# A change to a kernel

A Trainium2 kernel in Tile. Each change is traced through the code before it is run; then its result is given, and at the end why.

## The inputs

From the reference program:

~~~python
D_MODEL = 1024
BATCH = 1
SEQ = 512
DEPTH = 1
DEC_BATCH = 1
DEC_SEQ = 32
PAST_LEN = 512
CHUNK = 64
D_MIX = D_MODEL
RET_WIDTH = D_MIX // 2
RET_HEADS = 4
RET_DK = RET_WIDTH // RET_HEADS
RET_DV = RET_WIDTH // RET_HEADS
RET_ROPE_BASE = 10000.0
ATT_WIDTH = D_MIX - RET_WIDTH
ATT_HEADS = 8
ATT_DH = ATT_WIDTH // ATT_HEADS
ATT_ROT = ATT_DH // 4
IDX_HEADS = 8
IDX_DH = 64
IDX_ROT = IDX_DH // 4
TOPK_MAX = 256
ROPE_THETA = 500000.0
Q_BLOCK = 128
D_FF = 2816
LN_EPS = 1e-5
ALPHA = (2.0 * DEPTH) ** 0.25
BETA = (8.0 * DEPTH) ** -0.25
NEG = -1e30
IN_SIZES = (RET_WIDTH, RET_WIDTH, RET_HEADS * RET_DV, RET_HEADS * RET_DV,
            ATT_WIDTH, ATT_WIDTH, ATT_WIDTH, IDX_HEADS * IDX_DH, IDX_DH, IDX_HEADS)
IN_BETA = (1.0, 1.0, BETA, 1.0, 1.0, 1.0, BETA, 1.0, 1.0, 1.0)
D_IN = sum(IN_SIZES)
kernel_name = "hybrid_retention_dsa_streaming_encoder_step"
F32 = jnp.float32
_drawn_inputs = setup_inputs
def setup_inputs(seed: int = 0) -> dict:
    key = jax.random.key(seed)
    ks = jax.random.split(key, 32)
    nrm = jax.random.normal
    d_in_scale = jnp.asarray(np.concatenate([np.full((s,), b, np.float32) for s, b in zip(IN_SIZES, IN_BETA)]))
    return {
        'x_prompt': nrm(ks[0], (BATCH, SEQ, D_MODEL), F32),
        'x_sample': nrm(ks[1], (DEC_BATCH, DEC_SEQ, D_MODEL), F32),
        'c_prompt': nrm(ks[2], (BATCH, D_MODEL), F32),
        'c_sample': nrm(ks[3], (DEC_BATCH, D_MODEL), F32),
        'cache_k': nrm(ks[4], (DEPTH, DEC_BATCH, PAST_LEN, ATT_HEADS, ATT_DH), F32),
        'cache_v': nrm(ks[5], (DEPTH, DEC_BATCH, PAST_LEN, ATT_HEADS, ATT_DH), F32),
        'cache_idx_k': nrm(ks[6], (DEPTH, DEC_BATCH, PAST_LEN, IDX_DH), F32),
        'state_ret': nrm(ks[7], (DEPTH, DEC_BATCH, RET_HEADS, RET_DK, RET_DV), F32),
        'w_cond': nrm(ks[8], (DEPTH, D_MODEL, 9 * D_MODEL), F32) * (0.1 * D_MODEL ** -0.5),
        'b_cond': nrm(ks[9], (DEPTH, 9 * D_MODEL), F32) * 0.01,
        'ffn1_w_gate': nrm(ks[10], (DEPTH, D_MODEL, D_FF), F32) * D_MODEL ** -0.5,
        'ffn1_w_up': nrm(ks[11], (DEPTH, D_MODEL, D_FF), F32) * D_MODEL ** -0.5,
        'ffn1_w_down': nrm(ks[12], (DEPTH, D_FF, D_MODEL), F32) * (BETA * D_FF ** -0.5),
        'ln1_g': 1.0 + 0.02 * nrm(ks[13], (DEPTH, D_MODEL), F32),
        'ln1_b': 0.02 * nrm(ks[14], (DEPTH, D_MODEL), F32),
        'w_in': nrm(ks[15], (DEPTH, D_MODEL, D_IN), F32) * (D_MODEL ** -0.5) * d_in_scale,
        'w_out': nrm(ks[16], (DEPTH, D_MIX, D_MODEL), F32) * (BETA * D_MIX ** -0.5),
        'ln2_g': 1.0 + 0.02 * nrm(ks[17], (DEPTH, D_MODEL), F32),
        'ln2_b': 0.02 * nrm(ks[18], (DEPTH, D_MODEL), F32),
        'ffn2_w_gate': nrm(ks[19], (DEPTH, D_MODEL, D_FF), F32) * D_MODEL ** -0.5,
        'ffn2_w_up': nrm(ks[20], (DEPTH, D_MODEL, D_FF), F32) * D_MODEL ** -0.5,
        'ffn2_w_down': nrm(ks[21], (DEPTH, D_FF, D_MODEL), F32) * (BETA * D_FF ** -0.5),
        'ln3_g': 1.0 + 0.02 * nrm(ks[22], (DEPTH, D_MODEL), F32),
        'ln3_b': 0.02 * nrm(ks[23], (DEPTH, D_MODEL), F32),
    }
def setup_inputs(seed=0):
    import zlib
    import numpy as np
    out = dict(_drawn_inputs(seed))
    spreads = {}
    factors = {'ln2_g': 2.846, 'ln2_b': 2.875, 'ln3_g': 2.819, 'ln3_b': 2.91}
    for name, (base, spread) in spreads.items():
        noise = np.random.default_rng([zlib.crc32(name.encode()), seed]).standard_normal(out[name].shape)
        drawn = base * np.exp(spread * noise) if base else spread * noise
        out[name] = __import__('jax').numpy.asarray(drawn.astype(out[name].dtype))
    for name, factor in factors.items():
        out[name] = (out[name] * factor).astype(out[name].dtype)
    return out
~~~

## The kernel

This version passes the check below.

~~~python
import math
from contextlib import ExitStack
import numpy as np
import concourse.bass as bass
import concourse.tile as tile
from concourse import mybir
from concourse._compat import with_exitstack
F32 = mybir.dt.float32
FR = mybir.dt.float32r
I32 = mybir.dt.int32
AF = mybir.ActivationFunctionType
ALU = mybir.AluOpType
NOSYNC = mybir.DependencyInfo(mybir.DependencyClass.NoSync, mybir.DependencyReason.DATA)
P = 128
D = 1024
ND = D // P
TP = 512
TS = 32
T = TP + TS
HT = T // 2
FF = 2816
NF = FF // P
ALPHA = 2.0 ** 0.25
EPS = 1e-5
NEG = -1e30
MARK = -3.4e38
GAM = [1.0 - 2.0 ** (-5.0 - h) for h in range(4)]
HALVES = ((0, HT), (HT, T))
SEGS = ((((0, HT), 0),), (((HT, TP), 0), ((TP, T), 1)))
DOWN_G = ((0, 8), (8, 15), (15, 22))
@with_exitstack
def encoder_layer_kernel(ctx, tc, xT, cT, wc1, w_cond, b_condT, lnp, w_gu1, w_dn1, w_in, w_out, w_gu2, w_dn2,
                         ckT, cv, cikT, s0, cmat, ropes, dec, csm,
                         yT, akT, avT, ikT, st_p, st_s):
    nc = tc.nc
    ctx.enter_context(nc.allow_low_precision("operands are split exactly into two float32r parts"))
    const = ctx.enter_context(tc.tile_pool(name="const", bufs=1))
    up = ctx.enter_context(tc.tile_pool(name="up", bufs=34))
    wr = ctx.enter_context(tc.tile_pool(name="wr", bufs=3))
    wh = ctx.enter_context(tc.tile_pool(name="wh", bufs=4))
    sp = ctx.enter_context(tc.tile_pool(name="sp", bufs=4))
    sm = ctx.enter_context(tc.tile_pool(name="sm", bufs=4))
    pp = ctx.enter_context(tc.tile_pool(name="pp", bufs=4, space=bass.MemoryType.PSUM))
    def unit(name, dt=F32):
        return up.tile([P, 2, T], dt, name=name, tag="u")
    def scr(name, shape=None, dt=F32):
        return sp.tile(shape or [P, T], dt, name=name, tag="s", bufs=3)
    def half_scr(name, shape=None):
        return sp.tile(shape or [P, HT], F32, name=name, tag="t", bufs=4)
    def bank(tag, name):
        return pp.tile([P, 512], F32, name=name, tag=tag, bufs=dict(a=3, l=2, t=2, o=1)[tag])
    last = {}
    def ordered(kind, r):
        if kind in last:
            tc.add_manual_dep(r.ins, last[kind], NOSYNC, reason="order of issue")
        last[kind] = r.ins.name
    def load(*a):
        ordered("load", nc.sync.dma_start(*a))
    def mm(*a, **kw):
        ordered("pe", nc.tensor.matmul(*a, **kw))
    def turned(*a):
        ordered("pe", nc.tensor.transpose(*a))
    jobs = []
    flags = set()
    now = [0]
    def resume(job, base):
        n = next(job, None)
        if n is not None:
            jobs.append((base + n, job))
    def spawn(job):
        resume(job, now[0] + 1)
    def tick():
        now[0] += 1
        due = [j for t, j in jobs if t <= now[0]]
        jobs[:] = [x for x in jobs if x[0] > now[0]]
        for job in due:
            resume(job, now[0])
    c_sb = const.tile([P, ND, 2], F32, name="c_sb")
    load(c_sb, cT)
    cm = const.tile([P, 2 * P + 32], F32, name="cm")
    load(cm, cmat)
    ident, ones, e0 = cm[:, 0:P], cm[:, P:2 * P], cm[:, 2 * P:]
    bc = const.tile([P, 72], F32, name="bc")
    load(bc, b_condT)
    modT = const.tile([P, 2, 72], F32, name="modT")
    lp = const.tile([P, 6, ND], F32, name="lp")
    load(lp, lnp)
    cz = const.tile([P, ND, 32], F32, name="cz")
    nc.vector.memset(cz, 0.0)
    ct = const.tile([P, ND, 2], F32, name="ct")
    nc.scalar.activation(ct, c_sb, AF.Tanh, scale=0.5)
    nc.vector.tensor_scalar(ct, ct, 0.5, 0.5, op0=ALU.mult, op1=ALU.add)
    nc.vector.tensor_mul(cz[:, :, 0:2], ct, c_sb)
    def mod(r, m):
        return modT[:, r, 8 * m:8 * m + 8]
    def fetch_w(src, n, name):
        raw = wr.tile([P, ND, P], F32, name=f"wr_{name}", tag="wr")
        load(raw[:, :n, :], src)
        return raw
    def load_w(src, n, name, lo_eng=None, pool=None):
        return split_w(fetch_w(src, n, name), n, name, lo_eng, pool=pool)
    def split_w(raw, n, name, lo_eng=None, pin=False, pool=None):
        if pool is None:
            hl = wh.tile([P, 2, ND, P], FR, name=f"wh_{name}", tag="wh")
            hi, lo = hl[:, 0], hl[:, 1]
        else:
            hi, lo = (pool.tile([P, ND, P], FR, name=f"wu_{name}", tag="u") for _ in range(2))
        c = nc.scalar.copy(hi[:, :n, :], raw[:, :n, :])
        if pin:
            tc.keep_in_program_order(c)
        (lo_eng or nc.gpsimd).tensor_tensor(lo[:, :n, :], raw[:, :n, :], hi[:, :n, :].bitcast(F32), op=ALU.subtract)
        return hi, lo
    def mm3(ps, hl, k, act, a, b, start, stop):
        hi, lo = hl
        mm(ps, hi[:, k, :], act[:, 0, a:b], start=start, stop=False)
        mm(ps, hi[:, k, :], act[:, 1, a:b], start=False, stop=False)
        mm(ps, lo[:, k, :], act[:, 0, a:b], start=False, stop=stop)
    def new_h(name):
        return [unit(f"{name}{d}", FR) for d in range(ND)]
    def load_gu(w_gu, f):
        return [load_w(w_gu[f, which], ND, f"gu{which}") for which in range(2)]
    def k_outer(accs, act, i, step=2):
        a, b = HALVES[i]
        for k in range(ND):
            for hl, ps in accs:
                mm3(ps, hl, k, act[k], a, b, k == 0, k == ND - 1)
            if k % step == step - 1:
                tick()
    def ffn_mm(st, h, which, i):
        hls, banks = st
        a, b = HALVES[i]
        ps = bank("a" if which == 0 else "lt"[i], f"gu{which}_{i}")[:, :HT]
        for k in range(ND):
            mm3(ps, hls[which], k, h[k], a, b, k == 0, k == ND - 1)
        banks[which, i] = ps
        tick()
    def ffn_act(st, hid, i):
        a, b = HALVES[i]
        pg, pu = st[1][0, i], st[1][1, i]
        t = half_scr("tnh")
        nc.scalar.activation(t, pg, AF.Tanh, scale=0.5)
        nc.vector.scalar_tensor_tensor(t, t, 1.0, pg, op0=ALU.add, op1=ALU.mult)
        nc.vector.tensor_tensor(t, t, pu, op=ALU.mult)
        nc.scalar.copy(hid[:, 0, a:b], t)
        nc.vector.tensor_tensor(hid[:, 1, a:b], t, hid[:, 0, a:b].bitcast(F32), op=ALU.subtract)
    def ffn_up(w_gu, h, hid, f):
        st = load_gu(w_gu, f), {}
        for which in range(2):
            for i in range(2):
                ffn_mm(st, h, which, i)
        for i in range(2):
            ffn_act(st, hid, i)
    def xv(xr, d):
        return xr[d // 2][:, d % 2, :]
    def proj_residual(wsrc, grans, act, xr, coef, order, finish, need=()):
        last = grans[-1][1] - 1
        hls, banks, left = {}, {}, {}
        Q = scr("Q", [P, 2, HT])
        S = scr("S", [P, 2, HT])
        def shift(i):
            a, b = HALVES[i]
            p = half_scr("shs")
            nc.vector.tensor_add(p, xv(xr, 0)[:, a:b], xv(xr, 1)[:, a:b])
            nc.vector.tensor_add(p, p, xv(xr, 2)[:, a:b])
            pr = sp.tile([P, HT], FR, name="shr", tag="t", bufs=4)
            nc.vector.tensor_tensor(pr, p, xv(xr, 3)[:, a:b], op=ALU.add)
            yield 1
            pc = bank("t", "shp")
            mm(pc[:, :HT], onesr, pr, start=True, stop=True)
            c = half_scr("shc")
            nc.scalar.copy(c, pc[:, :HT])
            cb = c.unsqueeze(1).to_broadcast([P, 2, HT])
            for j in range(4):
                nc.vector.tensor_tensor(xr[j][:, :, a:b], xr[j][:, :, a:b], cb, op=ALU.subtract)
            for j in range(2):
                for e in range(2):
                    xe = xr[j][:, e, a:b]
                    if j + e == 0:
                        nc.scalar.activation(Q[:, i], xe, AF.Square)
                    else:
                        t = half_scr("sq")
                        nc.scalar.activation(t, xe, AF.Square)
                        nc.vector.tensor_add(Q[:, i], Q[:, i], t)
            nc.vector.tensor_add(S[:, i], xr[0][:, 0, a:b], xr[0][:, 1, a:b])
            nc.vector.tensor_add(S[:, i], S[:, i], xr[1][:, 0, a:b])
            nc.vector.tensor_add(S[:, i], S[:, i], xr[1][:, 1, a:b])
            for d in waiting[i]:
                gather(d, i)
            waiting[i] = None
        waiting = [[], []]
        def gather(d, i):
            a, b = HALVES[i]
            x = xv(xr, d)
            t = half_scr("sq")
            nc.scalar.activation(t, x[:, a:b], AF.Square)
            nc.vector.tensor_add(S[:, i], S[:, i], x[:, a:b])
            nc.vector.tensor_add(Q[:, i], Q[:, i], t)
        for d, k0, k1, i in order:
            if (d, k0) not in hls:
                g0, g1 = next(g for g in grans if g[0] <= k0 < g[1])
                hl = load_w(wsrc[d][:, g0:g1, :], g1 - g0, "dn", pool=up if len(grans) == 1 and d > 3 else None)
                hls.update({(d, k): (hl, k - g0) for k in range(g0, g1)})
            if (d, i) not in banks:
                banks[d, i] = bank("al"[i], f"dn{i}")
            a, b = HALVES[i]
            while i and not flags.issuperset(need):
                tick()
            ps = banks[d, i]
            for k in range(k0, k1):
                hl, e = hls[d, k]
                mm3(ps[:, :HT], hl, e, act[k], a, b, k == 0, k == last)
            if k1 - 1 < last:
                tick()
                continue
            x = xv(xr, d)
            for (sa, sb), r in SEGS[i]:
                nc.vector.scalar_tensor_tensor(x[:, sa:sb], ps[:, sa - a:sb - a], coef[r][:, d:d + 1], x[:, sa:sb],
                                               op0=ALU.mult, op1=ALU.add)
            if d == 3:
                spawn(shift(i))
            if d > 3:
                if waiting[i] is None:
                    gather(d, i)
                else:
                    waiting[i].append(d)
            if d == 7:
                spawn(finish(i, S, Q))
            tick()
    def ln_half(xr, S, Q, i):
        a, b = HALVES[i]
        pm = bank("t", "pm")
        mm(pm[:, :HT], ones, S[:, i], start=True, stop=True)
        pv = bank("t", "pv")
        mm(pv[:, :HT], ones, Q[:, i], start=True, stop=True)
        v, z = half_scr("lnv"), half_scr("lnz")
        y = sp.tile([P, HT], F32, name="lny", tag="rs", bufs=2)
        nc.scalar.activation(z, pm[:, :HT], AF.Square)
        nc.vector.scalar_tensor_tensor(v, pv[:, :HT], EPS, z, op0=ALU.add, op1=ALU.subtract)
        rsqrt(v, y, z)
        m = half_scr("lnm")
        nc.scalar.copy(m, pm[:, :HT])
        mean = m.unsqueeze(1).to_broadcast([P, 2, HT])
        for j in range(4):
            nc.gpsimd.tensor_tensor(xr[j][:, :, a:b], xr[j][:, :, a:b], mean, op=ALU.subtract)
        return y
    def rsqrt(v, y, z):
        yi = y.bitcast(I32)
        nc.vector.tensor_scalar(yi, v.bitcast(I32), 1, None, op0=ALU.logical_shift_right)
        nc.vector.tensor_scalar(yi, yi, -1, 0x5F3759DF, op0=ALU.mult, op1=ALU.add)
        for _ in range(3):
            nc.vector.scalar_tensor_tensor(z, y, -0.5, y, op0=ALU.mult, op1=ALU.mult)
            nc.vector.tensor_tensor(z, z, v, op=ALU.mult)
            nc.vector.scalar_tensor_tensor(y, z, 1.5, y, op0=ALU.add, op1=ALU.mult)
    def ln_to_h(xr, G, B, name):
        hn = new_h(name)
        rs = [None, None]
        def finish(i, S, Q):
            yield 1
            rs[i] = ln_half(xr, S, Q, i)
            a0 = HALVES[i][0]
            for d in range(ND):
                x, h = xv(xr, d), hn[d]
                t = half_scr("ht")
                for (a, b), r in SEGS[i]:
                    u = t[:, a - a0:b - a0]
                    nc.vector.scalar_tensor_tensor(u, x[:, a:b], G[r][:, d:d + 1], rs[i][:, a - a0:b - a0],
                                                   op0=ALU.mult, op1=ALU.mult)
                    nc.scalar.activation(h[:, 0, a:b], u, AF.Identity, bias=B[r][:, d:d + 1])
                    nc.vector.scalar_tensor_tensor(h[:, 1, a:b], u, B[r][:, d:d + 1], h[:, 0, a:b].bitcast(F32),
                                                   op0=ALU.add, op1=ALU.subtract)
        return hn, rs, finish
    def residual_next(xr, rs, al):
        for j in range(4):
            for i, (a, b) in enumerate(HALVES):
                rb = rs[i].unsqueeze(1).to_broadcast([P, 2, HT])
                nc.gpsimd.tensor_tensor(xr[j][:, :, a:b], xr[j][:, :, a:b], rb, op=ALU.mult)
            for d in (2 * j, 2 * j + 1):
                nc.scalar.activation(xv(xr, d), xv(xr, d), AF.Identity, bias=al[1][:, d:d + 1],
                                     scale=al[0][:, d:d + 1])
    def small(name):
        return const.tile([P, ND], F32, name=name)
    def mod_consts(n, msh, msc, lg, lb):
        G, B = [], []
        for r in range(2):
            g, bb = small(f"G{n}{r}"), small(f"B{n}{r}")
            nc.vector.tensor_scalar(g, mod(r, msc), 1.0, None, op0=ALU.add)
            nc.vector.tensor_mul(bb, g, lb)
            nc.vector.tensor_add(bb, bb, mod(r, msh))
            nc.vector.tensor_mul(g, g, lg)
            G.append(g)
            B.append(bb)
        return G, B
    def gate_coef(n, m, c):
        out = []
        for r in range(2):
            g = small(f"C{n}{r}")
            nc.vector.tensor_scalar(g, mod(r, m), c, c, op0=ALU.mult, op1=ALU.add)
            out.append(g)
        return out
    def alpha_ln(n, lg, lb):
        ag, ab = small(f"ag{n}"), small(f"ab{n}")
        nc.vector.tensor_scalar(ag, lg, ALPHA, None, op0=ALU.mult)
        nc.vector.tensor_scalar(ab, lb, ALPHA, None, op0=ALU.mult)
        return ag, ab
    xr = [unit(f"xr{j}") for j in range(4)]
    h = new_h("h1_")
    g1 = const.tile([P, 2, ND], F32, name="g1")
    sts = [([None, None], {}) for _ in range(2)]
    ACC = ((0, 0, 0, "a"), (0, 0, 1, "a"), (0, 1, 0, "a"), (0, 1, 1, "o"), (1, 0, 0, "t"), (1, 0, 1, "t"))
    done = [0] * len(ACC)
    def catch_up(n, top):
        f, which, i, tag = ACC[n]
        hls, banks = sts[f]
        a, b = HALVES[i]
        if top > done[n] and done[n] == 0:
            banks[which, i] = bank(tag, "gu_e")[:, :HT]
        while done[n] < top:
            k = done[n]
            mm3(banks[which, i], hls[which], k, h[k], a, b, k == 0, k == ND - 1)
            done[n] += 1
    wcs, raws = [], []
    for d in range(ND):
        for q in range(2):
            wcs.append(up.tile([P, 4, 256], F32, name="wc1", tag="u"))
            load(wcs[-1], wc1[d, q])
        if d % 2 == 0:
            load(xr[d // 2], xT[d:d + 2].rearrange("d p t -> p d t"))
        if d in (0, 1, 2, 5):
            raws.append(fetch_w(w_gu1[len(raws) // 2, len(raws) % 2], ND, "gu_e"))
    for d in range(ND):
        pc = bank("l", "c1")
        for q in range(2):
            w = wcs[2 * d + q]
            for k in range(4):
                for e in range(2):
                    j = 2 * (k % 2) + e
                    mm(pc[32 * j:32 * j + 32, 0:P], cz[:, 4 * q + k, :], w[:, k, P * e:P * e + P],
                                     start=(q == 0 and k < 2), stop=(q == 1 and k > 1), tile_position=(0, 32 * j),
                                     skip_group_check=True)
        if d in (0, 1, 2, 5):
            n = min(d, 3)
            sts[n // 2][0][n % 2] = split_w(raws[n], ND, "gu_e", nc.vector if n in (1, 2) else None, True)
        me = half_scr("me", [P, P])
        nc.scalar.copy(me, pc[:, 0:P])
        turned(pc[:, P:2 * P], me, ident)
        v = pc[:, P:2 * P].rearrange("p (k e z) -> p k e z", k=2, z=32)
        m = modT[:, :, 0:16].rearrange("p r (e x) -> p e r x", e=2)[:, :, :, d]
        bb = bc[:, 0:16].rearrange("p (e x) -> p e x", e=2)[:, :, d:d + 1].to_broadcast([P, 2, 2])
        nc.vector.tensor_tensor(m, v[:, 0, :, 0:2], bb, op=ALU.add)
        nc.vector.tensor_tensor(m, v[:, 1, :, 0:2], m, op=ALU.add)
        nc.vector.tensor_scalar(g1[:, :, d:d + 1], modT[:, :, 8 + d:9 + d], 1.0, None, op0=ALU.add)
        x = xv(xr, d)
        for i in range(2):
            for (a, b), r in SEGS[i]:
                sc, sh = g1[:, r, d:d + 1], modT[:, r, d:d + 1]
                nc.scalar.activation(h[d][:, 0, a:b], x[:, a:b], AF.Identity, bias=sh, scale=sc)
                f = half_scr("hf")[:, :b - a]
                nc.vector.tensor_scalar(f, x[:, a:b], sc, sh, op0=ALU.mult, op1=ALU.add)
                nc.vector.tensor_tensor(h[d][:, 1, a:b], f, h[d][:, 0, a:b].bitcast(F32), op=ALU.subtract)
        for n in range(len(ACC)):
            catch_up(n, d - n // 2)
    for top in (ND - 1, ND):
        for n in range(len(ACC)):
            catch_up(n, top)
    onesr = const.tile([P, P], FR, name="onesr")
    nc.vector.tensor_scalar(onesr, ones, 2.0, None, op0=ALU.mult)
    def cond_done(m, acc):
        yield 3
        pc = bank("o", "cc")
        for j in range(2):
            for r in range(2):
                g = 2 * j + r
                mm(pc[32 * g:32 * g + 32, :], e0, acc[r][:, 512 * j:512 * j + 512], start=True,
                   stop=True, tile_position=(0, 32 * g), skip_group_check=True)
        me = scr("mec", [P, 512])
        nc.scalar.copy(me, pc)
        yield 1
        pt = bank("t", "cct")
        for t in range(4):
            turned(pt[:, t * P:(t + 1) * P], me[:, t * P:(t + 1) * P], ident)
        v = pt.rearrange("p (t j r z) -> p r j t z", t=4, j=2, z=32)[:, :, :, :, 0]
        for r in range(2):
            nc.vector.tensor_tensor(modT[:, r, 8 * m:8 * m + 8].rearrange("p (j t) -> p j t", t=4), v[:, r],
                                    bc[:, 8 * m:8 * m + 8].rearrange("p (j t) -> p j t", t=4), op=ALU.add)
    def cond():
        for m in range(2, 9):
            acc = [up.tile([P, 1024], F32, name=f"ca{m}_{r}", tag="u") for r in range(2)]
            for d in range(ND):
                w = up.tile([P, 1024], F32, name=f"wc{m}_{d}", tag="u")
                load(w, w_cond[d * P:(d + 1) * P, 1024 * m:1024 * m + 1024])
                for r in range(2):
                    c = cz[:, d, r:r + 1]
                    if d == 0:
                        nc.vector.tensor_scalar(acc[r], w, c, None, op0=ALU.mult)
                    else:
                        nc.vector.scalar_tensor_tensor(acc[r], w, c, acc[r], op0=ALU.mult, op1=ALU.add)
                yield 1
            spawn(cond_done(m, acc))
    hid = []
    for f in range(NF):
        hid.append(unit("hid", FR))
        if f < 2:
            if f == 1:
                for i in range(2):
                    ffn_mm(sts[1], h, 1, i)
            for i in range(2):
                ffn_act(sts[f], hid[f], i)
        else:
            ffn_up(w_gu1, h, hid[f], f)
        if f == 1:
            for j in range(4):
                nc.gpsimd.tensor_scalar(xr[j], xr[j], ALPHA, 0.0, op0=ALU.mult, op1=ALU.add)
            spawn(cond())
    C1 = gate_coef(1, 2, 0.25)
    al1 = alpha_ln(1, lp[:, 0, :], lp[:, 1, :])
    al2 = alpha_ln(2, lp[:, 2, :], lp[:, 3, :])
    G2, B2 = mod_consts(2, 3, 4, lp[:, 0, :], lp[:, 1, :])
    DN = [(d, *g, i) for d in range(6) for g in DOWN_G for i in range(2)]
    DN += [(6, 0, 8, 0), (6, 0, 8, 1), (6, 8, 15, 0), (6, 8, 15, 1), (6, 15, 22, 0)]
    DN += [(7, *g, 0) for g in DOWN_G] + [(6, 15, 22, 1)] + [(7, *g, 1) for g in DOWN_G]
    h, rs, fin = ln_to_h(xr, G2, B2, "h2_")
    proj_residual(w_dn1, DOWN_G, hid, xr, C1, DN, fin)
    C2 = gate_coef(2, 5, 1.0)
    C3 = gate_coef(3, 8, 0.25)
    G3, B3 = mod_consts(3, 6, 7, lp[:, 2, :], lp[:, 3, :])
    xd = nc.dram_tensor("x_spill", [4, P, 2 * T], F32, kind="Internal").ap()
    def project(c, evac):
        hl = load_w(w_in[c], ND, "in")
        for i, (a, b) in enumerate(HALVES):
            ps = bank("a", "in")[:, :HT]
            for k in range(ND):
                mm3(ps, hl, k, h[k], a, b, k == 0, k == ND - 1)
            evac(ps, a, b)
            tick()
    SWAP = list(range(32))
    for q_ in range(8):
        SWAP[q_], SWAP[q_ + 8] = q_ + 8, q_
    def taken(name):
        zs = unit(name)
        def evac(ps, a, b):
            nc.scalar.copy(zs[:, 0, a:b], ps)
        return zs, evac
    def rope_partial(zs, out):
        z, sw = zs[:, 0, :], zs[:, 1, :]
        nc.vector.stream_shuffle(sw, z, SWAP)
        nc.gpsimd.tensor_mul(sw, sw, tabA[:, 1, :])
        nc.vector.tensor_mul(out, z, tabA[:, 0, :])
        nc.vector.tensor_add(out, out, sw)
    def project_partial(c, out):
        zs, evac = taken("zs")
        project(c, evac)
        rope_partial(zs, out)
    def project_full(c, out):
        sw = scr("sw")
        def evac(ps, a, b):
            nc.scalar.copy(sw[0:64, a:b], ps[64:128])
            nc.scalar.copy(sw[64:128, a:b], ps[0:64])
            nc.vector.tensor_mul(out[:, a:b], ps, tabR[:, 0, a:b])
        project(c, evac)
        nc.gpsimd.tensor_mul(sw, sw, tabR[:, 1, :])
        nc.vector.tensor_add(out, out, sw)
    def other(s):
        return slice(64 - 64 * s, 128 - 64 * s)
    def own(s):
        return slice(64 * s, 64 * s + 64)
    def stack(dst, src, s):
        nc.scalar.copy(dst[own(s)], src[own(s)])
        nc.vector.tensor_tensor(dst[other(s)], src[own(s)], dst[own(s)].bitcast(F32), op=ALU.subtract)
    def spread(hi, lo, src, s):
        nc.scalar.copy(hi[own(s)], src[own(s)])
        nc.scalar.copy(hi[other(s)], src[own(s)])
        nc.gpsimd.tensor_tensor(lo[own(s)], src[own(s)], hi[own(s)].bitcast(F32), op=ALU.subtract)
        nc.vector.tensor_tensor(lo[other(s)], src[own(s)], hi[own(s)].bitcast(F32), op=ALU.subtract)
    hls = [load_w(w_in[c], ND, "in", nc.gpsimd if c else nc.vector, up) for c in range(4)]
    misc = unit("misc")
    cs = misc[:, 0, 0:276]
    load(cs, csm)
    gk = cs[:, 0:16]
    gks = cs[:, 16:20]
    gq = cs[:, 20:148]
    sel = cs[:, 148:276]
    iqz = misc[:, 0, 288:544]
    nc.gpsimd.memset(iqz, 0.0)
    cik = misc[:, 1, 0:512]
    load(cik, cikT)
    tabA, tabR = unit("tabA"), unit("tabR")
    load(tabA, ropes[0])
    ix = unit("ix")
    ikd = ix[:, 0, :]
    zss, evs = zip(*[taken("zs") for _ in range(4)])
    for i, (a, b) in enumerate(HALVES):
        for c0 in (0, 2):
            accs = [(hls[c], bank(("aaao", "llaa")[i][c], "in")[:, :HT]) for c in (c0, c0 + 1)]
            k_outer(accs, h, i, 4)
            for c, (_, ps) in zip((c0, c0 + 1), accs):
                evs[c](ps, a, b)
    z = zss[0][:, 0, :]
    rope_partial(zss[0], ikd)
    iw = ix[:, 1, 0:32].rearrange("p (t f) -> p t f", t=4)
    iws = ix[:, 1, 32:34]
    ISC = (8.0 ** -0.5) * (64.0 ** -0.5)
    nc.sync.dma_start(ikT, ikd[0:64, :])
    nc.scalar.copy(ikd[64:128, TP:T], ikd[0:64, TP:T])
    iks = unit("iks", FR)
    spread(iks[:, 0, 0:TP], iks[:, 1, 0:TP], ikd[:, 0:TP], 0)
    def head_weights():
        yield 0
        piw = bank("t", "piw")
        for t in range(4):
            turned(piw[:, t * P:(t + 1) * P], z[:, t * P:(t + 1) * P], ident)
        nc.vector.tensor_scalar(iw, piw.rearrange("p (t f) -> p t f", t=4)[:, :, 64:72], ISC, None, op0=ALU.mult)
        piw = bank("t", "piws")
        turned(piw[0:32, 0:P], z[:, TP:T], ident)
        for hh in range(8):
            j = hh % 4
            nc.vector.tensor_scalar(iws[32 * j:32 * j + 32, hh // 4:hh // 4 + 1], piw[0:32, 64 + hh:65 + hh], ISC,
                                    None, op0=ALU.mult)
    spawn(head_weights())
    iq = []
    def index_query(c, zs):
        q = scr("iqf")
        rope_partial(zs, q)
        st = unit("iqs", FR)
        for s in range(2):
            hh = 2 * c + s
            stack(st[:, s, 0:TP], q[:, 0:TP], s)
            nc.gpsimd.tensor_copy(iqz[own(s), 32 * hh:32 * hh + 32], q[own(s), TP:T])
        iq.append(st)
    for c in range(3):
        index_query(c, zss[c + 1])
    zs4, ev4 = taken("zs")
    project(4, ev4)
    index_query(3, zs4)
    wk = [unit("wk0"), unit("wk1")]
    wkv = wk[1].rearrange("p a t -> p (a t)")
    work = {0: wkv[:, 896:1024], 1: wk[0][:, 1, 0:256], 2: wkv[:, 0:384], 3: wkv[:, 384:896],
            's': wk[0][:, 0, :]}
    def indexer():
        nc.vector.memset(work[0], 0.0)
        nc.vector.memset(work[0][0:64, 64:128], NEG)
        flags.add(("mask", 0))
        yield 2
        for t in range(1, 4):
            L = P * (t + 1)
            acc = work[t]
            for hh in range(8):
                ps = bank("l", "isc")
                lq = iq[hh // 2][:, hh % 2, t * P:(t + 1) * P]
                mm(ps[:, :L], lq, iks[:, 0, 0:L], start=True, stop=False)
                mm(ps[:, :L], lq, iks[:, 1, 0:L], start=False, stop=True)
                rl = scr("rl")
                nc.scalar.activation(rl[:, :L], ps[:, :L], AF.Relu)
                if hh == 0:
                    nc.vector.tensor_scalar(acc, rl[:, :L], iw[:, t, hh:hh + 1], None, op0=ALU.mult)
                else:
                    nc.vector.scalar_tensor_tensor(acc, rl[:, :L], iw[:, t, hh:hh + 1], acc, op0=ALU.mult,
                                                   op1=ALU.add)
                if hh % 2:
                    yield 1
            nc.vector.memset(acc[0:64, L - 64:L], NEG)
            flags.add(("score", t))
            if t == 1:
                spawn(topk())
        psA, psB = bank("a", "iss"), bank("o", "iss2")
        for g in range(2):
            ps, p2 = bank("l", "isg"), bank("l", "isg2")
            lq = iqz[:, 128 * g:128 * g + 128]
            mm(ps, lq, cik, start=True, stop=True)
            mm(p2[:, 0:32], lq, ikd[:, TP:T], start=True, stop=True)
            rl = scr("rls")
            nc.vector.tensor_scalar(rl[:, 0:512], ps, 0.0, iws[:, g:g + 1], op0=ALU.max, op1=ALU.mult)
            nc.vector.tensor_scalar(rl[:, 512:544], p2[:, 0:32], 0.0, iws[:, g:g + 1], op0=ALU.max, op1=ALU.mult)
            yield 1
            mm(psA, sel, rl[:, 0:512], start=(g == 0), stop=(g == 1))
            mm(psB[:, 0:32], sel, rl[:, 512:544], start=(g == 0), stop=(g == 1))
        nc.scalar.copy(work['s'][:, 0:512], psA)
        nc.scalar.copy(work['s'][:, 512:544], psB[:, 0:32])
        flags.add(("score", 's'))
    def topk():
        for t, rate in ((1, 4), (2, 3), (3, 2), ('s', 2)):
            while ("score", t) not in flags:
                yield 1
            w = work[t]
            for n in range(17 if t == 's' else 16):
                m8 = sm.tile([P, 8], F32, name="m8", tag="m8")
                nc.vector.max(m8, w)
                nc.vector.match_replace(w, in_to_replace=m8, in_values=w, imm_value=MARK)
                if n % rate == rate - 1:
                    yield 1
            nc.vector.tensor_scalar(w, w, -3.3e38, NEG, op0=ALU.is_gt, op1=ALU.mult)
            if t != 's':
                L = P * (t + 1)
                nc.vector.memset(w[0:64, L - 64:L], NEG)
            flags.add(("mask", t))
    spawn(indexer())
    def spill():
        yield 8
        residual_next(xr, rs, al1)
        for j in range(4):
            nc.sync.dma_start(xd[j], xr[j].rearrange("p a t -> p (a t)"))
    spawn(spill())
    def value_chunk(w, V, vsm, out, flag):
        z = scr("vz")
        def evac(ps, a, b):
            nc.scalar.copy(z[:, a:b], ps)
        def turn():
            yield 1
            pt = bank("t", "vt")
            for t in range(4):
                turned(pt[:, t * P:(t + 1) * P], z[:, t * P:(t + 1) * P], ident)
            nc.scalar.copy(V, pt)
            pt = bank("t", "vts")
            turned(pt[0:32, 0:P], z[:, TP:T], ident)
            nc.vector.tensor_copy(vsm, pt[0:32, 0:P])
            yield 1
            flags.add(flag)
        project(w, evac)
        if out is not None:
            nc.sync.dma_start(out, z)
        spawn(turn())
    def wait_for(*need):
        while not flags.issuperset(need):
            yield 1
    load(tabR, ropes[1])
    ret = [unit(f"ret{j}") for j in range(2)]
    def retention(hh):
        Dm = unit("Dm")
        load(Dm[:, 0, 0:512], dec[hh])
        Dh = Dm[:, 0, 0:512]
        S0 = Dm[:, 1, 0:128]
        load(S0, s0[hh])
        so, so2 = Dm[:, 1, 128:256], Dm[:, 1, 256:384]
        ss, qs = Dm[:, 1, 384:416], Dm[:, 1, 416:448]
        qk = unit("rqk")
        q, k = qk[:, 0, :], qk[:, 1, :]
        project_full(17 + hh, q)
        nc.gpsimd.tensor_mul(qs, q[:, TP:T], gq[:, 32 * hh:32 * hh + 32])
        project_full(21 + hh, k)
        sa, sb = unit("rsA"), unit("rsB")
        sT = [sa[:, 0, 0:512], sa[:, 1, 0:384], sb[:, 0, 0:256], sa[:, 1, 384:512]]
        on = sb[:, 1, 0:512]
        on2 = sb[:, 0, 256:384]
        ks = sb[:, 0, 384:512]
        vu = unit("rv")
        V = vu[:, 0, 0:512]
        vsm = vu[0:32, 1, 0:P]
        kt = vu[:, 1, P:P + 384]
        kt3 = sa[:, 0, 0:P]
        rt = ret[hh // 2][:, hh % 2, :]
        def side():
            yield 1
            for mt in range(4):
                if mt == 2:
                    yield 1
                n = TP - mt * P
                ps = bank("l", "rs")
                mm(ps[:, :n], k[:, mt * P:(mt + 1) * P], q[:, mt * P:TP], start=True, stop=True)
                nc.vector.tensor_mul(sT[mt], ps[:, :n], Dh[:, :n])
            yield 1
            pz = bank("l", "rz")
            mm(pz[0:32, 0:32], k[:, TP:T], q[:, TP:T], start=True, stop=True)
            nc.vector.tensor_mul(ss[0:32], pz[0:32, 0:32], Dh[0:32, 0:32])
            pk = bank("t", "rkt")
            for mt in range(3):
                turned(pk[:, mt * P:(mt + 1) * P], k[:, mt * P:(mt + 1) * P], ident)
            for mt in range(3):
                nc.scalar.activation(kt[:, mt * P:(mt + 1) * P], pk[:, mt * P:(mt + 1) * P], AF.Copy,
                                     scale=gk[:, 4 * hh + mt:4 * hh + mt + 1])
            yield from wait_for(("V", hh))
            po = bank("a", "ro")
            for nt in range(4):
                for mt in range(nt + 1):
                    mm(po[:, nt * P:(nt + 1) * P], sT[mt][:, (nt - mt) * P:(nt - mt + 1) * P],
                       V[:, mt * P:(mt + 1) * P], start=(mt == 0), stop=(mt == nt))
            head_norm(po.rearrange("p (n e) -> p n e", n=4), on.rearrange("p (n e) -> p n e", n=4), 4, P)
            yield 1
            po2 = bank("l", "ro2")
            mm(po2[0:32, 0:P], ss[0:32], vsm, start=True, stop=False)
            mm(po2[0:32, 0:P], qs, S0, start=False, stop=True)
            head_norm(po2[0:32, 0:P].unsqueeze(1), on2[0:32].unsqueeze(1), 1, 32)
            pk = bank("t", "rkt2")
            turned(pk[:, 0:P], k[:, 3 * P:TP], ident)
            turned(pk[0:32, P:2 * P], k[:, TP:T], ident)
            nc.scalar.activation(kt3, pk[:, 0:P], AF.Copy, scale=gk[:, 4 * hh + 3:4 * hh + 4])
            nc.scalar.activation(ks[0:32], pk[0:32, P:2 * P], AF.Copy, scale=gks[0:32, hh:hh + 1])
            yield 1
            pst = bank("l", "rst")
            for mt in range(4):
                mm(pst[:, 0:P], kt[:, mt * P:(mt + 1) * P] if mt < 3 else kt3,
                   V[:, mt * P:(mt + 1) * P], start=(mt == 0), stop=(mt == 3))
            nc.scalar.copy(so, pst[:, 0:P])
            nc.sync.dma_start(st_p[hh], so)
            ps2 = bank("l", "rst2")
            mm(ps2[:, 0:P], ks[0:32], vsm, start=True, stop=True)
            nc.vector.scalar_tensor_tensor(so2, S0, GAM[hh] ** 32, ps2[:, 0:P], op0=ALU.mult, op1=ALU.add)
            nc.sync.dma_start(st_s[hh], so2)
            yield 2
            pt = bank("t", "rot")
            for nt in range(4):
                turned(pt[:, nt * P:(nt + 1) * P], on[:, nt * P:(nt + 1) * P], ident)
            nc.scalar.activation(rt[:, 0:TP], pt, AF.Copy, scale=0.5)
            pt2 = bank("t", "rot2")
            turned(pt2[:, 0:32], on2[0:32], ident[0:32, 0:32])
            nc.scalar.activation(rt[:, TP:T], pt2[:, 0:32], AF.Copy, scale=0.5)
            flags.add(("ret", hh))
        spawn(side())
        value_chunk(25 + hh, V, vsm, None, ("V", hh))
    def head_norm(src, dst, n, rows):
        stt = sm.tile([P, 4, 6], F32, name="bst", tag="bst")
        mv = sm.tile([P, 4, 2], F32, name="bmv", tag="bmv")
        for j in range(n):
            nc.vector.bn_stats(stt[:rows, j, :], src[:, j, :])
            nc.vector.bn_aggr(mv[:rows, j, :], stt[:rows, j, :])
        w = sm.tile([P, 3, 4], F32, name="hnw", tag="hnw")
        nc.vector.tensor_scalar(w[:rows, 0, 0:n], mv[:rows, 0:n, 1], EPS, None, op0=ALU.add)
        rsqrt(w[:rows, 0, 0:n], w[:rows, 1, 0:n], w[:rows, 2, 0:n])
        for j in range(n):
            nc.vector.tensor_scalar(dst[:, j, :], src[:, j, :], mv[:rows, j, 0:1], w[:rows, 1, j:j + 1],
                                    op0=ALU.subtract, op1=ALU.mult)
    def softmax_rows(Pt, mx):
        nm = sm.tile([P, 1], F32, name="nm", tag="nm")
        nc.vector.tensor_scalar(nm, mx, -0.125, None, op0=ALU.mult)
        l = sm.tile([P, 1], F32, name="l", tag="l")
        nc.scalar.activation(Pt, Pt, AF.Exp, bias=nm, scale=0.125, accum_out=l)
        rl = sm.tile([P, 1], F32, name="rl", tag="rl")
        nc.vector.reciprocal(rl, l)
        nc.scalar.activation(Pt, Pt, AF.Copy, scale=rl)
    def masked(Pt, ps, bias, mx):
        nc.vector.tensor_tensor_reduce(out=Pt, in0=ps, in1=bias, scale=1.0, scalar=-3.0e38, op0=ALU.add, op1=ALU.max,
                                       accum_out=mx)
    Vs, stacks = {}, {}
    def pair_inputs(c):
        qk = unit("aqk")
        k, q = qk[:, 0, :], qk[:, 1, :]
        st = [unit("aqs", FR), unit("akh", FR), unit("akl", FR)]
        V = unit("aV")
        project_partial(5 + c, k)
        nc.sync.dma_start(akT[c], k)
        for s in range(2):
            spread(st[1][:, s, 0:TP], st[2][:, s, 0:TP], k[:, 0:TP], s)
        kn = V[:, 1, 64:96]
        nc.gpsimd.tensor_copy(kn, k[:, TP:T])
        project_partial(9 + c, q)
        for s in range(2):
            stack(st[0][:, s, 0:TP], q[:, 0:TP], s)
        qz = V[:, 1, 0:64]
        nc.gpsimd.memset(qz, 0.0)
        for s in range(2):
            nc.gpsimd.tensor_copy(qz[own(s), 32 * s:32 * s + 32], q[own(s), TP:T])
        Vs[c] = V
        stacks[c] = st
        value_chunk(13 + c, V[:, 0, 0:512], V[0:32, 1, 128:256], avT[c], ("pair", c))
    mixed = {}
    def mixed_part(m, src, a, b):
        nc.scalar.copy(mixed[m][:, 0, a:b], src)
        nc.vector.tensor_tensor(mixed[m][:, 1, a:b], src, mixed[m][:, 0, a:b].bitcast(F32), op=ALU.subtract)
    def sample_attention(g):
        yield from wait_for(("mask", 's'), ("pair", 2 * g + 1), ("att", 2 * g + 1))
        ck = unit("ck")
        load(ck[:, :, 0:512], ckT[2 * g:2 * g + 2].rearrange("c p t -> p c t"))
        cvt = up.tile([P, 4, 256], F32, name="cvt", tag="u")
        load(cvt, cv[g])
        yield 1
        ps, p2 = bank("l", "sl"), bank("l", "sl2")
        for j in range(4):
            c = 2 * g + j // 2
            lq = Vs[c][:, 1, 32 * (j % 2):32 * (j % 2) + 32]
            mm(ps[32 * j:32 * j + 32, :], lq, ck[:, j // 2, 0:512], start=True, stop=True, tile_position=(0, 32 * j),
               skip_group_check=True)
            mm(p2[32 * j:32 * j + 32, 0:32], lq, Vs[c][:, 1, 64:96], start=True, stop=True,
               tile_position=(0, 32 * j), skip_group_check=True)
        pu = unit("Psu")
        Pt = pu[:, 0, :]
        mx = sm.tile([P, 2], F32, name="mx2", tag="mx2")
        masked(Pt[:, 0:512], ps, work['s'][:, 0:512], mx[:, 0:1])
        masked(Pt[:, 512:544], p2[:, 0:32], work['s'][:, 512:544], mx[:, 1:2])
        m = sm.tile([P, 1], F32, name="mxs", tag="mx")
        nc.vector.tensor_max(m, mx[:, 0:1], mx[:, 1:2])
        softmax_rows(Pt, m)
        yield 2
        pt, pt2 = bank("t", "spt"), bank("t", "spt2")
        for t in range(4):
            turned(pt[:, t * P:(t + 1) * P], Pt[:, t * P:(t + 1) * P], ident)
        turned(pt2[0:32, 0:P], Pt[:, 512:544], ident)
        PT = pu[:, 1, 0:512]
        nc.scalar.copy(PT, pt)
        PT2 = half_scr("PsT2", [P, P])
        nc.scalar.copy(PT2[0:32], pt2[0:32, 0:P])
        yield 1
        po = bank("l", "spo")
        for j in range(4):
            hh = 4 * g + j
            pc = po[64 * (j % 2):64 * (j % 2) + 64, 32 * (j // 2):32 * (j // 2) + 32]
            for t in range(4):
                mm(pc, cvt[:, t, 64 * j:64 * j + 64], PT[:, t * P + 32 * j:t * P + 32 * j + 32], start=(t == 0),
                   stop=False, skip_group_check=True)
            v = Vs[hh // 2][0:32, 1, 128 + 64 * (j % 2):192 + 64 * (j % 2)]
            mm(pc, v, PT2[0:32, 32 * j:32 * j + 32], start=False, stop=True, skip_group_check=True)
        for e in range(2):
            mixed_part(4 + 2 * g + e, po[:, 32 * e:32 * e + 32], TP, T)
        flags.add(("sample", g))
    def attention():
        tiles = [(c, t) for c in range(4) for t in range(4)]
        pipe = [None] * 3
        pus, outs = {}, {}
        def logits(c, t):
            L = P * (t + 1)
            qs, kh, kl = stacks[c]
            for s in range(2):
                ps = bank("l", "lg")
                lq = qs[:, s, t * P:(t + 1) * P]
                mm(ps[:, :L], lq, kh[:, s, 0:L], start=True, stop=False)
                mm(ps[:, :L], lq, kl[:, s, 0:L], start=False, stop=True)
                pu = unit("Pu")
                mx = sm.tile([P, 1], F32, name="mx", tag="mx")
                masked(pu[:, 0, :L], ps[:, :L], work[t], mx)
                softmax_rows(pu[:, 0, :L], mx)
                pus[c, t, s] = pu
        def turn(c, t):
            L = P * (t + 1)
            for s in range(2):
                pu = pus[c, t, s]
                pt = bank("t", "pt")
                for kt in range(t + 1):
                    turned(pt[:, kt * P:(kt + 1) * P], pu[:, 0, kt * P:(kt + 1) * P], ident)
                nc.scalar.copy(pu[:, 1, :L], pt[:, :L])
        def values(c, t):
            if t == 0:
                outs[c] = bank("o", "po")
                mixed[4 + c] = unit("mx", FR)
            po, V = outs[c], Vs[c][:, 0, 0:512]
            for s in range(2):
                pu = pus[c, t, s]
                for kt in range(t + 1):
                    mm(po[own(s), t * P:(t + 1) * P], V[:, kt * P + 64 * s:kt * P + 64 * s + 64],
                       pu[:, 1, kt * P:(kt + 1) * P], start=(kt == 0), stop=(kt == t), skip_group_check=True)
            if t == 2:
                mixed_part(4 + c, po[:, 0:3 * P], 0, 3 * P)
                flags.add(("att0", c))
            if t == 3:
                mixed_part(4 + c, po[:, 3 * P:TP], 3 * P, TP)
                flags.add(("att", c))
        while tiles or any(pipe):
            item = None
            if tiles and flags.issuperset([("pair", tiles[0][0]), ("mask", tiles[0][1])]):
                item = tiles.pop(0)
            if pipe[2]:
                values(*pipe[2])
            if pipe[1]:
                turn(*pipe[1])
            if item:
                logits(*item)
            pipe = [item] + pipe[:2]
            yield 1
    for hh in range(4):
        retention(hh)
    spawn(attention())
    for g in range(2):
        spawn(sample_attention(g))
    for c in range(4):
        pair_inputs(c)
    for hh in range(4):
        mixed[hh] = unit("mx", FR)
        assert ("ret", hh) in flags
        rt = ret[hh // 2][:, hh % 2, :]
        def gated(ps, a, b):
            t = half_scr("rgt")
            nc.scalar.activation(t, ps, AF.Tanh, scale=0.5)
            nc.vector.scalar_tensor_tensor(t, t, 1.0, ps, op0=ALU.add, op1=ALU.mult)
            nc.vector.tensor_mul(t, t, rt[:, a:b])
            mixed_part(hh, t, a, b)
        project(29 + hh, gated)
    while ("att0", 3) not in flags:
        tick()
    OUT = [(d, 0, 8, i) for i in range(2) for d in range(ND)]
    xr = [unit(f"xq{j}") for j in range(4)]
    for j in range(4):
        load(xr[j].rearrange("p a t -> p (a t)"), xd[j])
    h, rs, fin = ln_to_h(xr, G3, B3, "h3_")
    proj_residual(w_out, ((0, 8),), mixed, xr, C2, OUT, fin, [("sample", 1)])
    hid = [unit("hid", FR), unit("hid", FR)]
    sts = [(load_gu(w_gu2, f), {}) for f in range(2)]
    for i in range(2):
        for f in range(2):
            for which in range(2):
                sts[f][1][which, i] = bank(("aaao", "llaa")[i][2 * f + which], "gu_e")[:, :HT]
        k_outer([(sts[f][0][w], sts[f][1][w, i]) for f in range(2) for w in range(2)], h, i)
        for f in range(2):
            ffn_act(sts[f], hid[f], i)
    residual_next(xr, rs, al2)
    for f in range(2, NF):
        hid.append(unit("hid", FR))
        ffn_up(w_gu2, h, hid[f], f)
    def finish_out(i, S, Q):
        a, b = HALVES[i]
        if i == 0:
            yield 1
        y = ln_half(xr, S, Q, i)
        for d in range(ND):
            x = xv(xr, d)[:, a:b]
            nc.vector.scalar_tensor_tensor(x, x, lp[:, 4, d:d + 1], y, op0=ALU.mult, op1=ALU.mult)
            nc.scalar.activation(x, x, AF.Identity, bias=lp[:, 5, d:d + 1])
            nc.sync.dma_start(yT[d][:, a:b], x)
    proj_residual(w_dn2, DOWN_G, hid, xr, C3, DN, finish_out)
    while jobs:
        tick()
_OUTS = [((ND, P, T), "float32"), ((4, P, T), "float32"), ((4, P, T), "float32"), ((64, T), "float32"),
         ((4, P, P), "float32"), ((4, P, P), "float32")]
def _rope_tables():
    f = np.float32
    pos = np.arange(T, dtype=f)
    out = np.zeros((2, P, 2, T), f)
    def cs(rot, base):
        inv = (f(1.0) / (f(base) ** (np.arange(0, rot, 2, dtype=f) / f(rot)))).astype(f)
        ang = pos[:, None] * inv[None, :]
        return np.cos(ang).T, np.sin(ang).T
    c, s = cs(16, 500000.0)
    out[0, :, 0, :] = 1.0
    for r0 in (0, 64):
        out[0, r0:r0 + 8, 0], out[0, r0 + 8:r0 + 16, 0] = c, c
        out[0, r0:r0 + 8, 1], out[0, r0 + 8:r0 + 16, 1] = -s, s
    c, s = cs(128, 10000.0)
    out[1, 0:64, 0], out[1, 64:128, 0] = c, c
    out[1, 0:64, 1], out[1, 64:128, 1] = -s, s
    return out
def _consts():
    m = np.arange(P)
    cmat = np.zeros((P, 2 * P + 32), np.float32)
    cmat[:, 0:P] = np.eye(P)
    cmat[:, P:2 * P] = 1.0 / D
    cmat[:, 2 * P] = 1.0
    g = np.array(GAM, np.float64)
    rel = np.arange(512)[None, :] - m[:, None]
    dec = np.where(rel[None] >= 0, g[:, None, None] ** np.maximum(rel, 0)[None], 0.0) * 128.0 ** -0.5
    csm = np.zeros((P, 276), np.float64)
    csm[:, 148:] = (m[:, None] % 32 == m[None, :] % 32)
    for h in range(4):
        for t in range(4):
            csm[:, 4 * h + t] = g[h] ** (511 - (t * P + m)) * 128.0 ** -0.5
        csm[:32, 16 + h] = g[h] ** (31 - m[:32]) * 128.0 ** -0.5
        csm[:, 20 + 32 * h:52 + 32 * h] = g[h] ** (np.arange(32)[None, :] + 1)
    return cmat, dec.astype(np.float32), csm.astype(np.float32)
def _in_columns():
    r = np.arange
    ik, iw = r(4096, 4160), r(4160, 4168)
    cols = [np.concatenate([ik, iw, ik[:56]])]
    for base in (3584, 2560, 2048, 3072, 0, 512, 1024, 1536):
        cols += [r(base + P * c, base + P * c + P) for c in range(4)]
    return cols
def kernel(x_prompt, x_sample, c_prompt, c_sample, cache_k, cache_v, cache_idx_k, state_ret,
           w_cond, b_cond, ffn1_w_gate, ffn1_w_up, ffn1_w_down, ln1_g, ln1_b, w_in, w_out, ln2_g, ln2_b,
           ffn2_w_gate, ffn2_w_up, ffn2_w_down, ln3_g, ln3_b):
    import concourse.bacc as _bacc
    from concourse.bass_utils import run_bass_kernel_spmd as _run
    A = np.asarray
    cmat, dec, csm = _consts()
    def blocks(w):
        w = A(w)
        k, n = w.shape[0] // P, w.shape[1] // P
        return w.reshape(k, P, n, P).transpose(2, 1, 0, 3)
    def gate_up(g, u):
        return np.stack([blocks(g[0]), blocks(u[0])], axis=1)
    win, wc = A(w_in)[0], A(w_cond)[0]
    ins = {
        "xT": np.concatenate([A(x_prompt)[0], A(x_sample)[0]], 0).T.reshape(ND, P, T),
        "cT": np.stack([A(c_prompt)[0].reshape(ND, P).T, A(c_sample)[0].reshape(ND, P).T], -1),
        "wc1": wc[:, :2 * D].reshape(2, 4, P, 2, ND, P).transpose(4, 0, 2, 1, 3, 5).reshape(ND, 2, P, 4, 256),
        "w_cond": wc,
        "b_condT": A(b_cond)[0].reshape(72, P).T,
        "lnp": np.stack([A(v)[0].reshape(ND, P).T for v in (ln1_g, ln1_b, ln2_g, ln2_b, ln3_g, ln3_b)], 1),
        "w_gu1": gate_up(A(ffn1_w_gate), A(ffn1_w_up)),
        "w_dn1": blocks(A(ffn1_w_down)[0]),
        "w_in": np.stack([win[:, c].reshape(ND, P, P).transpose(1, 0, 2) for c in _in_columns()]),
        "w_out": blocks(A(w_out)[0]),
        "w_gu2": gate_up(A(ffn2_w_gate), A(ffn2_w_up)),
        "w_dn2": blocks(A(ffn2_w_down)[0]),
        "ckT": A(cache_k)[0, 0].reshape(512, 512).T.reshape(4, P, 512),
        "cv": A(cache_v)[0, 0].reshape(4, P, 2, 256).transpose(2, 1, 0, 3),
        "cikT": np.concatenate([A(cache_idx_k)[0, 0].T] * 2, 0),
        "s0": A(state_ret)[0, 0],
        "cmat": cmat, "ropes": _rope_tables(), "dec": dec, "csm": csm,
    }
    nc = _bacc.Bacc("TRN2", target_bir_lowering=False, num_devices=1)
    arrays, args = {}, []
    for name, a in ins.items():
        a = np.ascontiguousarray(a)
        arrays[f"in_{name}"] = a
        args.append(nc.dram_tensor(f"in_{name}", a.shape, mybir.dt.from_np(a.dtype), kind="ExternalInput").ap())
    for i, (shape, dtype) in enumerate(_OUTS):
        args.append(nc.dram_tensor(f"out_{i}", shape, mybir.dt.from_np(np.dtype(dtype)), kind="ExternalOutput").ap())
    with tile.TileContext(nc) as tc:
        encoder_layer_kernel(tc, *args)
    res = _run(nc, [arrays], core_ids=[0]).results[0]
    yT, akT, avT, ikT, sp_, ss_ = (res[f"out_{i}"] for i in range(6))
    y = yT.reshape(D, T).T
    k = akT.reshape(512, T).T.reshape(1, 1, T, 8, 64)
    v = avT.reshape(512, T).T.reshape(1, 1, T, 8, 64)
    ik = ikT.T.reshape(1, 1, T, 64)
    c = np.ascontiguousarray
    return (c(y[:TP][None]), c(y[TP:][None]), c(k[:, :, :TP]), c(v[:, :, :TP]), c(ik[:, :, :TP]),
            c(sp_[None, None]), c(k[:, :, TP:]), c(v[:, :, TP:]), c(ik[:, :, TP:]), c(ss_[None, None]))
~~~

## The check

Each version is built for the chip and then run in the instruction-level simulator with its race detector on. The run must end, and the outputs must be finite and agree with the reference within bounds. A version can fail by a data race, a semaphore race, a deadlock, NaN or inf, wrong values, a read of memory that it has not written, or a refusal by the build. The simulator fills memory that was never written with NaN and refuses most reads of bytes that still belong to an earlier tile. Tile gives a tile its slot at its first write; tiles of one tag take their slots in the order in which the code first writes them, while other ready work may be reordered; a deadlock over slots is found when the kernel is built.

## Change 1, to the kernel above

~~~diff
--- before.py
+++ after.py
@@ -325,7 +325,7 @@
             load(wcs[-1], wc1[d, q])
         if d % 2 == 0:
             load(xr[d // 2], xT[d:d + 2].rearrange("d p t -> p d t"))
-        if d in (0, 1, 2, 5):
+        if d in (0, 1, 2, 7):
             raws.append(fetch_w(w_gu1[len(raws) // 2, len(raws) % 2], ND, "gu_e"))
     for d in range(ND):
         pc = bank("l", "c1")
@@ -339,9 +339,12 @@
                                      skip_group_check=True)
         if d in (0, 1, 2, 5):
             n = min(d, 3)
-            sts[n // 2][0][n % 2] = split_w(raws[n], ND, "gu_e", nc.vector if n in (1, 2) else None, True)
+            sts[n // 2][0][n % 2] = split_w(raws[n], ND, "gu_e", nc.vector if n in (1, 2) else None, True,
+                                             up if n < 2 else None)
         me = half_scr("me", [P, P])
         nc.scalar.copy(me, pc[:, 0:P])
+        for n in range(2, len(ACC)):
+            catch_up(n, d - n // 2)
         turned(pc[:, P:2 * P], me, ident)
         v = pc[:, P:2 * P].rearrange("p (k e z) -> p k e z", k=2, z=32)
         m = modT[:, :, 0:16].rearrange("p r (e x) -> p e r x", e=2)[:, :, :, d]
@@ -357,8 +360,8 @@
                 f = half_scr("hf")[:, :b - a]
                 nc.vector.tensor_scalar(f, x[:, a:b], sc, sh, op0=ALU.mult, op1=ALU.add)
                 nc.vector.tensor_tensor(h[d][:, 1, a:b], f, h[d][:, 0, a:b].bitcast(F32), op=ALU.subtract)
-        for n in range(len(ACC)):
-            catch_up(n, d - n // 2)
+        for n in range(2):
+            catch_up(n, d)
     for top in (ND - 1, ND):
         for n in range(len(ACC)):
             catch_up(n, top)
~~~

### Trace

1. The hunks in order.
- Load loop: the fourth `fetch_w` moves from d=5 to d=7 (pool `wr`, tag "wr", 3 slots, and the order of loads on the sync queue).
- `split_w` for n=0,1 gets `pool=up`: two [P, ND, P] FR tiles in tag "u" (34 slots) instead of one `wh` tile.
- `catch_up(n, d - n // 2)` for n=2..5 moves between the `me` copy and `turned`.
- The tail loop keeps n=0,1 with top d, since `n // 2` is 0 there.

2. Call and shapes. The signature is `split_w(raw, n, name, lo_eng=None, pin=False, pool=None)`, so the sixth positional argument is pool. For d=0,1,2,5, n is 0,1,2,3: pool is `up`, `up`, None, None. `mm3` reads `hi[:, k, :]`, which a [P, 8, 128] tile supports. Bytes per partition are 8*128*4 = 4096, under the 2*544*4 = 4352 of a unit, so the slots do not grow. ScalarE writes hi in SBUF; GpSimd (n=0) or VectorE (n=1) writes lo in SBUF. No PSUM operand reaches GpSimd.

3. Which weights land in `raws[3]`? The index is `len(raws) // 2, len(raws) % 2`, still [1,1]. Its consumer is `split_w(raws[3])` at d=5 of the second loop, written after the whole load loop, so the data has a writer first.

4. Do the 34 "u" slots suffice? `wcs` takes 16, xr 4, h 8 and the new tiles 4: 32 even if no wc1 tile is released. hid[0] and hid[1] make 34. The wc1 tiles end with the conditioning matmuls and the four weight tiles end with `catch_up` at top 8, before hid grows. Late in FFN1, xr 4 + h 8 + hid 22 = 34, as before; the new tiles are gone by then. The conditioning accumulators and weights also come after that release.

5. Can slot order form a cycle with the loads? The fourth "wr" tile needs raw 0's slot, released only by the hi0 copy and lo0 subtract. Those now make first writes in tag "u", behind all 16 wc1 tiles and four xr tiles. With the fetch at d=5, wc1 loads 12 to 15 and xr[3] would sit behind a load waiting for raw 0: a cycle. With `d in (0, 1, 2, 7)`, iteration 7 issues wcs[14], wcs[15], then the fetch; xr[3] was issued at d=6. Every earlier "u" first write is therefore ahead of the blocked load. At hi0 only 20 slots are used. Raw 0 is loaded early, so hi0 and lo0 proceed and free the slot. The cycle is absent.

6. The pinned ScalarE copy at d=5 waits for `raws[3]`. That load needs wc1 loads, which have free slots, and the d=0 split, already earlier on ScalarE. Nothing needed for it lies behind the d=5 copy. This closes.

7. Moved `catch_up`: are h and the weights written yet? At d=0 tops are -1 and -2: nothing runs. At d=1, tops are 0 and -1. At d=2, n=2,3 have top 1 and read h[0] with raw 1's split (d=1). At d=3, n=4,5 have top 1 and read h[0] with raw 2's split (d=2); n=2,3 read h[1]. At d=7, n=2,3 read h[5] and n=4,5 read h[4]. The largest k is d-2, so the not-yet-written h[d] is never touched. n=0,1 reach k=d-1 after h[d], as before.

8. PSUM. Tags a=3, l=2, t=2, o=1. n=0,1 take "a" at d=1 and n=2 takes the third at d=2; n=3 takes "o"; n=4,5 take "t" at d=3. The moved matmuls sit between pc's group end and the transpose into `pc[:, P:2 * P]`, but write other banks. By the Trainium skill's PSUM page, `first_mm` clears bits only in its own bank and quadrants, so neither group disturbs the other. The conditioning group is already complete and its copy to `me` is a tracked same-bank dependency.

9. Does PE order create a cycle through `me` or `t`? `me` is one of four "t" scratch tiles and `catch_up` takes no scratch. PE waits only on h from earlier iterations and splits at or before this d. The transpose follows later, and its consumers are later still. No cycle.

10. The finishing tops (7, 8) still bring all `done` counters to 8 with start at k=0 and stop at k=7. `ffn_mm(sts[1], h, 1, i)` still finds `sts[1][0][1]`. Its i=1 bank "t" waits for `ffn_act(sts[1], …, 0)`, which needs only the i=0 matmuls; unchanged. Each sum keeps its k order, so values stay the same.

11. Weighing: no fault was found. The riskiest new access is the first write of hi0 in tag "u" while the fourth fetch waits on raw 0; `if d in (0, 1, 2, 7)` closes it by placing that load behind all wc1 and xr loads. The forecast is a pass.

Verdict before the run: it passes the check (chance of passing: 91 in 100).

### Result

The version passed the check.

## Why change 1 passed

A near version deadlocked:

~~~text
DeadlockException: Deadlock detected!
Tile hf_219 (needed by I-220, InstTensorScalarPtr from kernel.py::361) is waiting for a slot of tag 't' of pool 'sp' (bufs=4); all of that tag's slots are held by hf_176, hf_180, hf_184, hf_215.
Tile wr_gu_e_137 (needed by I-138, InstDMACopy from kernel.py::58) is waiting for a slot of tag 'wr' of pool 'wr' (bufs=3); all of that tag's slots are held by wr_gu_e_109, wr_gu_e_115, wr_gu_e_122.
If the tiles on a line above must be live at the same time, raise bufs= for their tag or give some of them another tag.
  line 994, in kernel: with tile.TileContext(nc) as tc:
~~~

From that version to this one:

~~~diff
--- before.py
+++ after.py
@@ -326,5 +326,5 @@
         if d % 2 == 0:
             load(xr[d // 2], xT[d:d + 2].rearrange("d p t -> p d t"))
-        if d in (0, 1, 2, 5):
+        if d in (0, 1, 2, 7):
             raws.append(fetch_w(w_gu1[len(raws) // 2, len(raws) % 2], ND, "gu_e"))
     for d in range(ND):
~~~

The risk lies in the first writes of tag "u". `split_w` for n=0 now takes hi and lo from `up`, and tiles of one tag are first written in code order, so hi0 comes behind all 16 wc1 loads and the four xr loads. Raw 0's slot in "wr" (3 slots) is freed only by the hi0 copy and the lo0 subtract, and the fourth `fetch_w` needs that slot.

With the fetch at d=5, it is issued after wc1 loads 0 to 11. `ordered("load", ...)` puts wc1 loads 12 to 15 and xr[3] behind it. The fourth fetch waits for hi0, hi0 waits for those five first writes, and they wait for the fetch. The message shows the stuck fetch of this cycle: wr_gu_e_137 wants a slot held by wr_gu_e_109, _115 and _122. The hf line is likely a consequence: h tiles also carry tag "u", so the `hf` scratch tiles that wait to be subtracted cannot free their slots.

With `if d in (0, 1, 2, 7)`, the fetch follows wcs[14], wcs[15] and xr[3] in issue order. All 20 early tiles fit in 34 slots, so hi0 proceeds and raw 0 is freed. The kernel before the change kept d=5 safely because its hi0 took tag "wh". The deciding rule comes from the stated slot order and the `ordered` code; the message confirms the stuck "wr" slot.

The trace in hindsight. The forecast was right. Step 5 decided it: it named the cycle that d=5 would create, "wc1 loads 12 to 15 and xr[3] would sit behind a load waiting for raw 0", and the line that removes it. The near version's deadlock agrees. Step 6 is loose: it puts the whole d=0 split on ScalarE, while only the hi0 copy runs there and the lo0 subtract runs on `nc.gpsimd`. Recounts hold: 16 + 4 + 8 + 4 = 32 slots in step 4, 20 slots before hi0 in step 5, and a largest k of d-2 for n=2 to 5 in step 7. The pass settles for the build and the simulator the doubts of steps 6, 8 and 9 on the pinned copy, the banks and the PE order; a run on a chip is not run.

To carry over. When a tile moves to another tag, list every first write that comes before it in the new tag and check that none of them is queued behind a load that waits for the slot this tile's writer frees.
